# A change to a kernel

A Trainium2 kernel in Tile for eight cores. Each change is traced through the code before it is run; then its result is given, and at the end why.

## The inputs

From the reference program:

~~~python
D_MODEL = 1024
BATCH = 1
SEQ = 512
DEPTH = 1
SSD_EXPAND = 2
D_INNER = SSD_EXPAND * D_MODEL
SSD_HEAD_DIM = 64
SSD_HEADS = D_INNER // SSD_HEAD_DIM
SSD_GROUPS = 8
SSD_STATE = 128
SSD_CONV = 5
SSD_CHUNK = 128
CONV_DIM = D_INNER + 2 * SSD_GROUPS * SSD_STATE
ATTN_HEAD_DIM = 64
ATTN_Q_HEADS = D_MODEL // ATTN_HEAD_DIM
ATTN_KV_HEADS = 4
ATTN_WIDTH = ATTN_Q_HEADS * ATTN_HEAD_DIM
KV_WIDTH = ATTN_KV_HEADS * ATTN_HEAD_DIM
WINDOW = 128
BLOCK = 128
N_BUCKETS = 32
MAX_DISTANCE = 128
D_FF = 4 * D_MODEL
EPS = 1e-6
IN_SPLITS = (D_INNER, CONV_DIM, 2 * SSD_HEADS, ATTN_WIDTH, KV_WIDTH, KV_WIDTH, 2 * D_MODEL)
N_IN = sum(IN_SPLITS)
kernel_name = 'hybrid_ssd_swa_encoder'
_drawn_inputs = setup_float32
def setup_float32(seed: int = 0) -> dict:
    key = jax.random.key(0)
    ks = jax.random.split(key, 24)
    f32 = jnp.float32
    nrm = lambda k, shape, s: jax.random.normal(k, shape, f32) * s
    gain = lambda k, shape: 1.0 + 0.05 * jax.random.normal(k, shape, f32)
    dt0 = jnp.exp(jax.random.uniform(ks[10], (DEPTH, 2, SSD_HEADS), f32, math.log(1e-3), math.log(1e-1)))
    return {
        'x': jax.random.normal(ks[0], (BATCH, SEQ, D_MODEL), f32),
        'pre_mix_norm': gain(ks[1], (DEPTH, D_MODEL)),
        'w_in': nrm(ks[2], (DEPTH, D_MODEL, N_IN), D_MODEL ** -0.5),
        'b_gate': nrm(ks[3], (DEPTH, 2 * D_MODEL), 0.1),
        'conv_w': nrm(ks[4], (DEPTH, SSD_CONV, 1, CONV_DIM), SSD_CONV ** -0.5),
        'conv_b': nrm(ks[5], (DEPTH, CONV_DIM), 0.02),
        'dt_bias': dt0 + jnp.log(-jnp.expm1(-dt0)),
        'a_log': jnp.log(jax.random.uniform(ks[6], (DEPTH, 2, SSD_HEADS), f32, 1.0, 16.0)),
        'd_skip': gain(ks[7], (DEPTH, SSD_HEADS)),
        'ssd_norm': gain(ks[8], (DEPTH, D_INNER)),
        'w_ssd_out': nrm(ks[9], (DEPTH, D_INNER, D_MODEL), D_INNER ** -0.5),
        'attn_sink': nrm(ks[11], (DEPTH, ATTN_Q_HEADS), 0.5),
        'rel_bias_table': nrm(ks[12], (N_BUCKETS, ATTN_Q_HEADS), 0.5),
        'w_attn_out': nrm(ks[13], (DEPTH, ATTN_WIDTH, D_MODEL), ATTN_WIDTH ** -0.5),
        'w_o': nrm(ks[14], (DEPTH, D_MODEL, D_MODEL), D_MODEL ** -0.5),
        'post_mix_norm': gain(ks[15], (DEPTH, D_MODEL)),
        'pre_mlp_norm': gain(ks[16], (DEPTH, D_MODEL)),
        'w_mlp_in': nrm(ks[17], (DEPTH, D_MODEL, D_FF), D_MODEL ** -0.5),
        'w_mlp_out': nrm(ks[18], (DEPTH, D_FF, D_MODEL), D_FF ** -0.5),
        'post_mlp_norm': gain(ks[19], (DEPTH, D_MODEL)),
    }
def setup_float32(seed=0):
    import zlib
    import numpy as np
    out = dict(_drawn_inputs(seed))
    spreads = {}
    factors = {'d_skip': 3.011, 'attn_sink': 8.0, 'conv_b': 2.76}
    for name, (base, spread) in spreads.items():
        noise = np.random.default_rng([zlib.crc32(name.encode()), seed]).standard_normal(out[name].shape)
        drawn = base * np.exp(spread * noise) if base else spread * noise
        out[name] = __import__('jax').numpy.asarray(drawn.astype(out[name].dtype))
    for name, factor in factors.items():
        out[name] = (out[name] * factor).astype(out[name].dtype)
    return out
def setup_inputs():
    return {k: jnp.asarray(v).astype(jnp.bfloat16) for k, v in setup_float32(0).items()}
~~~

## The kernel

This version passes the check below. Lines that stand in the diff are not repeated here, as marked.

~~~python
from concourse import mybir
import concourse.bass as bass
import numpy as np
import ml_dtypes
BF = mybir.dt.bfloat16
F32 = mybir.dt.float32
OP = mybir.AluOpType
AF = mybir.ActivationFunctionType
AX = mybir.AxisListType
ALL = ("core_a", "core_b", "hbm")
NEG = -1e30
EPS = 1e-6
W_X, W_B, W_C, W_DT, W_Q, W_K, W_V, W_G = 2048, 4096, 5120, 6144, 6208, 7232, 7488, 7744
BUCKET_START = [0, 1, 2, 3, 4, 5, 6, 7, 8, 12, 16, 23, 32, 46, 64, 91]
def input_shard_spec():
    return {
        "w_mlp_in": (None, None, ALL),
        "w_mlp_out": (None, ALL, None),
        "ssd_norm": (None, ALL),
        "d_skip": (None, ALL),
        "rel_bias_table": (None, ALL),
        "attn_sink": (None, ALL),
        "dt_bias": (None, None, ALL),
        "a_log": (None, None, ALL),
    }
def _constants():
    i = np.arange(128)
    ident = np.eye(128)
    upper = (i[:, None] <= i[None, :]).astype(np.float64)
    lower = (i[:, None] >= i[None, :]).astype(np.float64)
    mask_f = np.where(i[None, :] >= i[:, None], 0.0, NEG)
    mask_b = np.where(i[None, :] <= i[:, None], 0.0, NEG)
    ones = np.ones((128, 128))
    sel = np.zeros((128, 8, 128))
    for dh in range(8):
        sel[dh, dh, :] = 1.0
        sel[8 + dh, dh, :] = 1.0
    ind = np.zeros((128, 8, 4))
    for hl in range(2):
        for c in range(4):
            for dh in range(8):
                ind[hl * 32 + c * 8 + dh, dh, c] = 1.0
    hot = np.zeros((128, 512))
    for m in range(511):
        rel = m - 255
        n = abs(rel)
        if n > 128:
            hot[32, m] = NEG
        else:
            b = max(k for k in range(16) if BUCKET_START[k] <= n)
            hot[b + (16 if rel > 0 else 0), m] = 1.0
    parts = [ident, upper, lower, mask_f, mask_b, ones, ones / 256.0, ones / 1024.0,
             sel.reshape(128, -1), ind.reshape(128, -1), hot]
    offs, at = [], 0
    for p in parts:
        offs.append((at, at + p.shape[1]))
        at += p.shape[1]
    return np.concatenate(parts, 1).astype(ml_dtypes.bfloat16), offs
def kernel(tc, ins, outs):
    nc = tc.nc
    V, S, G, T = nc.vector, nc.scalar, nc.gpsimd, nc.tensor
    GROUP = [list(range(8))]
    pid = nc.partition_id()
    consts, offs = _constants()
    cdram = nc.inline_tensor(consts, name="consts")
    x = ins["x"][0]
    w_in = ins["w_in"][0].rearrange("(k p) c -> p k c", p=128)
    with tc.sbuf_pool(name="sb", bufs=1) as sb, \
            tc.sbuf_pool(name="wk", bufs=2) as wk, \
            tc.psum_pool(name="pm", bufs=4) as pm, \
            tc.psum_pool(name="pt", bufs=2) as pt, \
            tc.psum_pool(name="pa", bufs=2) as pa, \
            tc.tile_pool(name="dr", bufs=1, space=bass.MemoryType.DRAM) as dr:
        def mm(shape=(128, 512), dt=F32):
            return pm.tile(list(shape), dt, name="mm")
        def tp(shape, dt=BF):
            return pt.tile(list(shape), dt, name="tp")
        def at(shape=(128, 512), dt=F32):
            return pa.tile(list(shape), dt, name="at")
        xh = sb.tile([128, 2, 4, 1024], BF, name="xh", tag="a16")
        xt, hn = xh[:, 0], xh[:, 1]
# ... lines 82 to 88 stand in the diff
        sel = C(8).rearrange("p (d s) -> p d s", d=8)
        ind = C(9).rearrange("p (d c) -> p d c", d=8)
        hot = C(10)
        prow = sb.tile([128, 128], BF, name="prow")
        G.memset(prow[:], 0.0)
        cw = ins["conv_w"][0, :, 0, :]
# ... lines 95 to 112 stand in the diff
        wz = sb.tile([128, 8, 256], BF, name="wz", tag="w4b")
        wg = sb.tile([128, 8, 2, 128], BF, name="wg", tag="w4c")
        wq = sb.tile([128, 8, 128], BF, name="wq")
        wkk = sb.tile([128, 8, 2, 64], BF, name="wkk")
        wvd = sb.tile([128, 8, 72], BF, name="wvd")
# ... lines 118 to 148 stand in the diff
        w1h = [sb.tile([128, 8, 256], BF, name="w1h%d" % i, tag="w4" + "ab"[i]) for i in range(2)]
        w2 = sb.tile([128, 4, 1024], BF, name="w2")
        def bulk(out, name):
            nc.sync.dma_start(out=out, in_=ins[name][0].rearrange("(k p) c -> p k c", p=128))
        bulk(wao[:], "w_attn_out")
        bulk(wso[:], "w_ssd_out")
        bulk(wo[:], "w_o")
        for i in range(2):
            nc.sync.dma_start(out=w1h[i][:], in_=ins["w_mlp_in"][0].rearrange("(k p) c -> p k c", p=128)[:, :, 256 * i:256 * i + 256])
# ... lines 158 to 191 stand in the diff
                V.tensor_scalar(out=dg[:, t, k, :], in0=ident, scalar1=pf[:, 5 * t + k:5 * t + k + 1],
                                scalar2=None, op0=OP.mult)
        bgh = sb.tile([128, 2], F32, name="bgh")
# ... lines 195 to 261 stand in the diff
        V.scalar_tensor_tensor(out=dtv[:], in0=dtr[:], scalar=0.0, in1=dtl[:], op0=OP.max, op1=OP.add)
        ea = sm("ea", F32, (128, 8))
        S.activation(ea[:], small[:, 8:16], AF.Exp)
        av, ah, al = sm("av"), sm("ah", BF), sm("al", BF)
        V.scalar_tensor_tensor(out=av[:], in0=dtv[:], scalar=-1.0, in1=ea[:].unsqueeze(1).broadcast_to([128, 4, 8]), op0=OP.mult, op1=OP.mult)
        V.tensor_copy(ah[:], av[:])
        V.tensor_tensor(out=al[:], in0=av[:], in1=ah[:], op=OP.subtract)
        dtm, lndt = sm("dtm"), sm("lndt")
        V.tensor_scalar(out=dtm[:], in0=dtv[:], scalar1=1e-18, scalar2=None, op0=OP.max)
        S.activation(lndt[:], dtm[:], AF.Ln)
        csp = tp([128, 2, 4, 8], F32)
        for d, tri in ((0, upper), (1, lower)):
            for n, src in enumerate((ah, al)):
                T.matmul(csp[:, 0, :, 4 * d:4 * d + 4], tri, src[:, :, 4 * d:4 * d + 4], start=n == 0, stop=n == 1)
        for n, src in enumerate((ah, al)):
            T.matmul(csp[:, 1], ones1, src[:], start=n == 0, stop=n == 1)
        cs = sm("cs", F32, (128, 2, 4, 8))
        V.tensor_copy(cs[:], csp[:])
        cshl = sm("cshl", BF, (128, 4, 16))
        V.tensor_copy(cshl[:, :, 0:8], cs[:, 0])
        V.tensor_tensor(out=cshl[:, :, 8:16], in0=cs[:, 0], in1=cshl[:, :, 0:8], op=OP.subtract)
        sbias, bhl = sm("sbias"), sm("bhl", BF, (128, 2, 4, 8))
        V.tensor_tensor(out=sbias[:], in0=lndt[:], in1=cs[:, 0], op=OP.subtract)
        V.tensor_copy(bhl[:, 0], sbias[:])
        V.tensor_tensor(out=bhl[:, 1], in0=sbias[:], in1=bhl[:, 0], op=OP.subtract)
        wsum, wexp, dec = sm("wsum"), sm("wexp", BF), sm("dec")
        V.tensor_tensor(out=wsum[:], in0=sbias[:], in1=cs[:, 1], op=OP.add)
        S.activation(wexp[:], wsum[:], AF.Exp)
        S.activation(dec[:], cs[:, 1], AF.Exp)
        crp = tp([16, 4, 128])
        for c in range(4):
            T.transpose(crp[:, c, :], cshl[:, c, :], ident)
        csr = sm("csr", BF, (16, 512))
        V.tensor_copy(csr[:], crp[:].rearrange("p a b -> p (a b)"))
        brp = tp([64, 128])
# ... lines 297 to 302 stand in the diff
            for t in range(3):
                T.transpose(xp[:, t, :], xc[:, t, c * 128:(c + 1) * 128], ident)
            V.tensor_copy(xtok[:, c], xp[:])
        xw = sb.tile([128, 4, 2, 4, 64], BF, name="xw")
        for c in range(4):
            for d in range(2):
                if (d == 0 and c == 3) or (d == 1 and c == 0):
                    continue
                G.tensor_tensor(out=xw[:, c, d], in0=xtok[:, c, 0:2, :].rearrange("p a (b f) -> p (a b) f", b=2),
                                in1=wexp[:, c, 4 * d:4 * d + 4].unsqueeze(2).broadcast_to([128, 4, 64]), op=OP.mult)
        cbp = mm((128, 4, 128))
        for c in range(4):
            T.matmul(cbp[:, c, :], xc[:, 2, c * 128:(c + 1) * 128], xc[:, 3, c * 128:(c + 1) * 128], start=True, stop=True)
        cbs = sb.tile([128, 512], BF, name="cbs")
        S.copy(cbs[:], cbp[:].rearrange("p a b -> p (a b)"))
        hst = sb.tile([128, 2, 4, 256], BF, name="hst")
        for d in range(2):
            order = [0, 1, 2] if d == 0 else [3, 2, 1]
            nxt = 1 if d == 0 else -1
            for n, c in enumerate(order):
                sp = mm((128, 256))
                T.matmul(sp[:], xtok[:, c, 2, :], xw[:, c, d].rearrange("p a b -> p (a b)"), start=True, stop=True)
                if n == 0:
                    V.tensor_copy(hst[:, d, c + nxt, :], sp[:])
                else:
                    tmp = wk.tile([128, 256], F32, name="stmp")
                    V.tensor_tensor(out=tmp[:].rearrange("p (a b) -> p a b", a=4),
# ... lines 330 to 389 stand in the diff
                k0, k1 = max(b - 1, 0), min(b + 1, 3)
                nk = k1 - k0 + 1
                lo = 129 if b == 0 else 0
                wd = nk * 128 + 1
                q0 = 0 if b == 0 else 1
                sp = at((128, 385))
                T.matmul(sp[:, 0:wd], ident, bias[:, a, lo:lo + wd], start=True, stop=False)
                T.matmul(sp[:, q0:q0 + nk * 128], qT[64 * a:64 * a + 64, b * 128:(b + 1) * 128],
                         kT[64 * a:64 * a + 64, k0 * 128:(k1 + 1) * 128], start=False, stop=True)
                nm = wk.tile([128, 1], F32, name="nm")
                V.tensor_reduce(out=nm[:], in_=sp[:, 0:wd], axis=AX.X, op=OP.max, negate=True)
                p = wk.tile([128, 385], BF, name="p")
                den = wk.tile([128, 1], F32, name="den")
                S.activation(p[:, 0:wd], sp[:, 0:wd], AF.Exp, bias=nm[:], accum_out=den[:])
                rv = wk.tile([128, 1], F32, name="rv")
                V.reciprocal(rv[:], den[:])
                pn = wk.tile([128, 384], BF, name="pn")
                V.tensor_scalar(out=pn[:, 0:nk * 128], in0=p[:, q0:q0 + nk * 128], scalar1=rv[:], scalar2=None, op0=OP.mult)
                pp = tp([128, 3, 128])
                for k in range(nk):
                    T.transpose(pp[:, k, :], pn[:, k * 128:(k + 1) * 128], ident)
                pT = wk.tile([128, 3, 128], BF, name="pT")
                V.tensor_copy(pT[:, 0:nk, :], pp[:, 0:nk, :])
                for k in range(nk):
# ... lines 414 to 419 stand in the diff
            with tc.collective(replica_groups=GROUP, shared_outs=[dst], sems=1) as cc:
                (rsem,) = cc.sems
                inc = cc.remote_dma_broadcast_einops(dst, src, remote_sem=rsem, rearrange="R p S f -> S p R f")
                cc.wait_inc(rsem, inc, acquire=[dst])
        def fl(t):
            return t[:].rearrange("p s a f -> p s (a f)")
        a2a(fl(recvA), fl(sendA))
        a2a(fl(recvY), fl(sendY))
        xop = tp([128, 8, 64])
        for k in range(8):
            T.transpose(xop[:, k, :], xo[:, k * 128:(k + 1) * 128], ident[0:64, 0:64])
        xoT = sb.tile([128, 8, 64], BF, name="xoT")
        V.tensor_copy(xoT[:], xop[:])
        pat = mm((128, 8, 64))
        for j in range(8):
            for k in range(8):
                T.matmul(pat[:, j, :], wao[:, k, j * 128:(j + 1) * 128], recvA[:, k, 0, :], start=k == 0, stop=k == 7)
        ga = sb.tile([128, 8, 64], F32, name="ga", tag="f0")
        V.scalar_tensor_tensor(out=ga[:], in0=recvA[:, :, 2, :], scalar=1.0, in1=pat[:], op0=OP.add, op1=OP.mult)
        pss = mm((128, 8, 64))
        for j in range(8):
            for k in range(16):
                T.matmul(pss[:, j, :], wso[:, k, j * 128:(j + 1) * 128], recvY[:, k // 2, k % 2, :], start=k == 0, stop=k == 15)
        gs = sb.tile([128, 8, 64], F32, name="gs", tag="f1")
        V.scalar_tensor_tensor(out=gs[:], in0=recvA[:, :, 1, :], scalar=1.0, in1=pss[:], op0=OP.add, op1=OP.mult)
        mT = sb.tile([128, 8, 64], BF, name="mT")
        V.tensor_tensor(out=mT[:], in0=gs[:], in1=ga[:], op=OP.add)
        pmx = mm((128, 8, 64))
        for j in range(8):
            for k in range(8):
                T.matmul(pmx[:, j, :], wo[:, k, j * 128:(j + 1) * 128], mT[:, k, :], start=k == 0, stop=k == 7)
# ... lines 451 to 457 stand in the diff
                T.matmul(vps[:], ones1024, q[:, j, :], start=j == 0, stop=j == 7)
            l = sb.tile([128, 64], F32, name=name + "l")
            rr = sb.tile([128, 64], F32, name=name + "r")
            S.activation(l[:], vps[:], AF.Ln, bias=eps[:])
            S.activation(rr[:], l[:], AF.Exp, scale=-0.5)
            return rr[:].unsqueeze(1).broadcast_to([128, 8, 64])
        g2h = sb.tile([128, 8], F32, name="g2h")
        V.tensor_scalar(out=g2h[:], in0=pf[:, G2:G2 + 8], scalar1=0.5, scalar2=None, op0=OP.mult)
        r2 = rms(pmx[:], 0.5, "n2")
        t2 = sb.tile([128, 8, 64], F32, name="t2", tag="f0")
        V.tensor_tensor(out=t2[:], in0=pmx[:], in1=g2h[:].unsqueeze(2).broadcast_to([128, 8, 64]), op=OP.mult)
        V.tensor_tensor(out=t2[:], in0=t2[:], in1=r2, op=OP.mult)
        x2 = sb.tile([128, 8, 64], F32, name="x2")
        V.tensor_tensor(out=x2[:], in0=t2[:], in1=xoT[:], op=OP.add)
        r3 = rms(x2[:], 1.0, "n3")
        t3 = sb.tile([128, 8, 64], F32, name="t3", tag="f1")
        V.tensor_tensor(out=t3[:], in0=x2[:], in1=gbc(G3), op=OP.mult)
        h2 = sb.tile([128, 512], BF, name="h2")
        V.tensor_tensor(out=h2[:].rearrange("p (j f) -> p j f", j=8), in0=t3[:], in1=r3, op=OP.mult)
        late = sb.tile([128, 2, 8, 512], BF, name="late", tag="c16")
        hall = late[:, 0]
        with tc.collective(replica_groups=GROUP, shared_outs=[hall], sems=1) as cc:
            (rsem,) = cc.sems
            inc = cc.remote_dma_broadcast_einops(hall, h2[:], remote_sem=rsem, repeat="R p f -> S p R f")
            cc.wait_inc(rsem, inc, acquire=[hall])
        hv = hall.rearrange("p r (j f) -> p r j f", j=8)
        hid = sb.tile([128, 4, 512], BF, name="hid", tag="u4")
        for f in range(4):
            ps = mm((128, 8, 64))
            for k in range(8):
                T.matmul(ps[:], w1h[f // 2][:, k, (f % 2) * 128:(f % 2) * 128 + 128], hv[:, :, k, :], start=k == 0, stop=k == 7)
            rl = wk.tile([128, 512], BF, name="rl")
            S.activation(rl[:], ps[:].rearrange("p a b -> p (a b)"), AF.Relu)
            V.tensor_tensor(out=hid[:, f, :], in0=rl[:], in1=rl[:], op=OP.mult)
        sendF = sb.tile([128, 8, 8, 64], BF, name="sendF", tag="b8")
        for j in range(8):
            ps = mm()
            for f in range(4):
                T.matmul(ps[:], w2[:, f, j * 128:(j + 1) * 128], hid[:, f, :], start=f == 0, stop=f == 3)
            if j % 2 == 0:
                S.copy(sendF[:, :, j, :], ps[:].rearrange("p (s f) -> p s f", s=8))
            else:
                V.tensor_copy(sendF[:, :, j, :], ps[:].rearrange("p (s f) -> p s f", s=8))
        recvF = late[:, 1].rearrange("p r (a b) -> p r a b", a=8)
        a2a(late[:, 1], fl(sendF))
        pf2 = mm()
        for r in range(8):
            T.matmul(pf2[:], ident, recvF[:, r].rearrange("p a b -> p (a b)"), start=r == 0, stop=r == 7)
        pfv = pf2[:].rearrange("p (a b) -> p a b", a=8)
        r4 = rms(pfv, 1.0, "n4")
        t4 = sb.tile([128, 8, 64], F32, name="t4", tag="f0")
        V.tensor_tensor(out=t4[:], in0=pfv, in1=gbc(G4), op=OP.mult)
        V.tensor_tensor(out=t4[:], in0=t4[:], in1=r4, op=OP.mult)
        o = sb.tile([128, 8, 64], BF, name="o")
        V.tensor_tensor(out=o[:], in0=t4[:], in1=x2[:], op=OP.add)
        op_ = tp([128, 4, 128])
        o2 = sb.tile([128, 4, 2, 64], BF, name="o2")
        V.tensor_copy(o2[:], o[:].rearrange("p (b a) f -> p a b f", b=2))
        for a in range(4):
            T.transpose(op_[:, a, :], o2[:, a].rearrange("p b f -> p (b f)"), ident)
        ot = sb.tile([128, 512], BF, name="ot")
        V.tensor_copy(ot[:], op_[:].rearrange("p a b -> p (a b)"))
        oall = sb.tile([128, 8, 512], BF, name="oall", tag="d32")
        with tc.collective(replica_groups=GROUP, shared_outs=[oall[:]], sems=1) as cc:
            (rsem,) = cc.sems
            inc = cc.remote_dma_broadcast_einops(oall[:], ot[:], remote_sem=rsem, repeat="R p f -> S p R f")
            cc.wait_inc(rsem, inc, acquire=[oall[:]])
# ... lines 525 to 527 stand in the diff
~~~

## The check

Each version is built for the chip and then run in the instruction-level simulator with its race detector on. The run must end, and the outputs must be finite and agree with the reference within bounds. A version can fail by a data race, a semaphore race, a deadlock, NaN or inf, wrong values, a read of memory that it has not written, or a refusal by the build. The simulator fills memory that was never written with NaN and refuses most reads of bytes that still belong to an earlier tile. Tile gives a tile its slot at its first write; tiles of one tag take their slots in the order in which the code first writes them, while other ready work may be reordered; a deadlock over slots is found when the kernel is built. The race detector takes semaphore waits and drains, with what follows from them, as order. Queue order serves between TensorE's matmuls and transposes, except in the row-tile case below; on another engine it does not order a compute instruction's write after an earlier compute instruction's read, whatever the distance. It also counts as data races, when nothing orders them, two engines on one PSUM bank and 32-partition quadrant, reads included; two matmuls from different row tiles of one tiling mode into one bank and quadrant; and two Pool instructions in which different Q7 cores both read or both write the same 16 partitions, the cores being counted from each operand's start partition. A wait on an engine's compute instruction covers its earlier compute instructions. Most reads of SBUF or PSUM bytes last written under another tensor's name are refused, padding included.

## Change 1, to the kernel above

~~~diff
--- before.py
+++ after.py
@@ -82,7 +82,7 @@
         for t in range(4):
             nc.sync.dma_start(out=xt[:, t, :], in_=x[t * 128:(t + 1) * 128, :])
         cst = sb.tile([128, consts.shape[1]], BF, name="cst")
-        S.dma_start(out=cst[:], in_=cdram[:])
+        S.dma_start(out=cst[:, 0:128], in_=cdram[:, 0:128])
         def C(n):
             return cst[:, offs[n][0]:offs[n][1]]
         ident, upper, lower, mask_f, mask_b, ones1, ones256, ones1024 = (C(n) for n in range(8))
@@ -95,18 +95,20 @@
         cb = ins["conv_b"][0]
         def rows(ap, k):
             return ap.rearrange("(k p) -> k p", k=k)
-        S.dma_start(out=prow[28:36, :], in_=rows(ins["pre_mix_norm"][0], 8))
+        g1r = sb.tile([8, 128], BF, name="g1r")
+        S.dma_start(out=g1r[:], in_=rows(ins["pre_mix_norm"][0], 8))
+        S.dma_start(out=cst[:, 128:], in_=cdram[:, 128:])
         ch_off = [pid * 256, pid * 256 + 128, pid * 128 + 2048, pid * 128 + 3072]
         for t in range(4):
-            S.dma_start(out=prow[5 * t:5 * t + 5, :], in_=cw[:, bass.ds(ch_off[t], 128)])
-        S.dma_start(out=prow[20:22, :], in_=rows(cb[bass.ds(pid * 256, 256)], 2))
-        S.dma_start(out=prow[22:23, :], in_=rows(cb[bass.ds(pid * 128 + 2048, 128)], 1))
-        S.dma_start(out=prow[23:24, :], in_=rows(cb[bass.ds(pid * 128 + 3072, 128)], 1))
-        S.dma_start(out=prow[24:26, :], in_=rows(ins["ssd_norm"][0], 2))
-        S.dma_start(out=prow[26:28, :], in_=ins["b_gate"][0].rearrange("(h c) -> h c", h=2)[:, bass.ds(pid * 128, 128)])
-        S.dma_start(out=prow[36:44, :], in_=rows(ins["post_mix_norm"][0], 8))
-        S.dma_start(out=prow[44:52, :], in_=rows(ins["pre_mlp_norm"][0], 8))
-        S.dma_start(out=prow[52:60, :], in_=rows(ins["post_mlp_norm"][0], 8))
+            G.dma_start(out=prow[5 * t:5 * t + 5, :], in_=cw[:, bass.ds(ch_off[t], 128)])
+        G.dma_start(out=prow[20:22, :], in_=rows(cb[bass.ds(pid * 256, 256)], 2))
+        G.dma_start(out=prow[22:23, :], in_=rows(cb[bass.ds(pid * 128 + 2048, 128)], 1))
+        G.dma_start(out=prow[23:24, :], in_=rows(cb[bass.ds(pid * 128 + 3072, 128)], 1))
+        G.dma_start(out=prow[24:26, :], in_=rows(ins["ssd_norm"][0], 2))
+        G.dma_start(out=prow[26:28, :], in_=ins["b_gate"][0].rearrange("(h c) -> h c", h=2)[:, bass.ds(pid * 128, 128)])
+        G.dma_start(out=prow[36:44, :], in_=rows(ins["post_mix_norm"][0], 8))
+        G.dma_start(out=prow[44:52, :], in_=rows(ins["pre_mlp_norm"][0], 8))
+        G.dma_start(out=prow[52:60, :], in_=rows(ins["post_mlp_norm"][0], 8))
         wx = sb.tile([128, 8, 256], BF, name="wx", tag="w4a")
         wb = sb.tile([128, 8, 128], BF, name="wb", tag="w2b")
         wc = sb.tile([128, 8, 128], BF, name="wc", tag="w2c")
@@ -118,31 +120,31 @@
         kvh = pid // 2
         def wload(out, col, n):
             nc.sync.dma_start(out=out, in_=w_in[:, :, bass.ds(col, n)])
+        for d in range(2):
+            wload(wvd[:, :, 64 + 4 * d:68 + 4 * d], pid * 4 + (W_DT + 32 * d), 4)
+        wload(wvd[:, :, 0:64], kvh * 64 + W_V, 64)
         wload(wx[:], pid * 256 + W_X, 256)
         wload(wb[:], pid * 128 + W_B, 128)
         wload(wc[:], pid * 128 + W_C, 128)
-        for d in range(2):
-            wload(wvd[:, :, 64 + 4 * d:68 + 4 * d], pid * 4 + (W_DT + 32 * d), 4)
-        wload(wvd[:, :, 0:64], kvh * 64 + W_V, 64)
+        wload(wq[:], pid * 128 + W_Q, 128)
+        wload(wkk[:, :, 0, :], kvh * 64 + W_K, 64)
         wload(wz[:], pid * 256, 256)
         for h in range(2):
             wload(wg[:, :, h, :], pid * 128 + (W_G + 1024 * h), 128)
-        wload(wq[:], pid * 128 + W_Q, 128)
-        wload(wkk[:, :, 0, :], kvh * 64 + W_K, 64)
         small = sb.tile([128, 16], BF, name="small")
-        S.dma_start(out=small[:, 0:8].rearrange("p (d r) -> p d r", d=2), in_=ins["dt_bias"][0].unsqueeze(0).broadcast_to([128, 2, 4]))
-        S.dma_start(out=small[:, 8:16].rearrange("p (d r) -> p d r", d=2), in_=ins["a_log"][0].unsqueeze(0).broadcast_to([128, 2, 4]))
+        G.dma_start(out=small[:, 0:8].rearrange("p (d r) -> p d r", d=2), in_=ins["dt_bias"][0].unsqueeze(0).broadcast_to([128, 2, 4]))
+        G.dma_start(out=small[:, 8:16].rearrange("p (d r) -> p d r", d=2), in_=ins["a_log"][0].unsqueeze(0).broadcast_to([128, 2, 4]))
         dsk = sb.tile([128, 2], BF, name="dsk")
         dsv = ins["d_skip"][0].rearrange("(h j) -> j h", j=2)
         for j in range(2):
-            S.dma_start(out=dsk[64 * j:64 * j + 64, :], in_=dsv[j:j + 1, :].broadcast_to([64, 2]))
+            G.dma_start(out=dsk[64 * j:64 * j + 64, :], in_=dsv[j:j + 1, :].broadcast_to([64, 2]))
         snk = sb.tile([128, 2], BF, name="snk")
-        S.dma_start(out=snk[:], in_=ins["attn_sink"][0:1, :].broadcast_to([128, 2]))
+        G.dma_start(out=snk[:], in_=ins["attn_sink"][0:1, :].broadcast_to([128, 2]))
         tab = sb.tile([64, 2], BF, name="tab")
         G.memset(tab[32:33, :], 1.0)
-        S.dma_start(out=tab[0:32, :], in_=ins["rel_bias_table"][:, :])
+        G.dma_start(out=tab[0:32, :], in_=ins["rel_bias_table"][:, :])
         xo = sb.tile([64, 1024], BF, name="xo")
-        S.dma_start(out=xo[:], in_=x[bass.ds(pid * 64, 64), :])
+        G.dma_start(out=xo[:], in_=x[bass.ds(pid * 64, 64), :])
         wao = sb.tile([128, 8, 1024], BF, name="wao", tag="c16")
         wso = sb.tile([128, 16, 1024], BF, name="wso", tag="d32")
         wo = sb.tile([128, 8, 1024], BF, name="wo", tag="a16")
@@ -158,34 +160,58 @@
         bulk(w2[:], "w_mlp_out")
         eps = sb.tile([128, 1], F32, name="eps")
         V.memset(eps[:], EPS)
+        sched = tc.manual_schedule(engines={mybir.EngineType.Activation})
+        sched.__enter__()
+        S.preload_act_table_set("natural_log_exp_and_others")
+        warm = sb.tile([128, 512], BF, name="warm")
+        V.memset(warm[:], 0.0)
+        wps = at()
+        for i in range(12):
+            T.matmul(wps[:], warm[:, 0:128], warm[:], start=True, stop=True)
         ss = sb.tile([128, 4], F32, name="ss")
         rs = sb.tile([128, 4], F32, name="rs")
         lnv = sb.tile([128, 4], F32, name="lnv")
         hT = sb.tile([128, 8, 512], BF, name="hT", tag="b8")
         hp = [mm((128, 2, 512), BF) for _ in range(4)]
         for t in range(4):
-            junk = wk.tile([128, 1024], BF, name="junk")
-            if t % 2 == 0:
+            for k in range(8):
+                T.transpose(hp[k // 2][:, k % 2, t * 128:(t + 1) * 128], xt[:, t, k * 128:(k + 1) * 128], ident)
+            if t < 2:
+                junk = wk.tile([128, 1024], BF, name="junk")
                 S.activation(junk[:], xt[:, t, :], AF.Square, accum_out=ss[:, t:t + 1])
-            else:
-                V.scalar_tensor_tensor(out=junk[:], in0=xt[:, t, :], scalar=1.0, in1=xt[:, t, :],
-                                       op0=OP.mult, op1=OP.mult, accum_out=ss[:, t:t + 1])
-            S.activation(lnv[:, t:t + 1], ss[:, t:t + 1], AF.Ln, bias=eps[:], scale=1.0 / 1024)
-            S.activation(rs[:, t:t + 1], lnv[:, t:t + 1], AF.Exp, scale=-0.5)
-            V.tensor_scalar(out=hn[:, t, :], in0=xt[:, t, :], scalar1=rs[:, t:t + 1], scalar2=None, op0=OP.mult)
-            for k in range(8):
-                T.transpose(hp[k // 2][:, k % 2, t * 128:(t + 1) * 128], hn[:, t, k * 128:(k + 1) * 128], ident)
+        gps = tp([128, 8])
+        T.transpose(gps[:], g1r[:], ident[0:8, 0:8])
+        g1f = sb.tile([128, 8], F32, name="g1f")
+        V.tensor_copy(g1f[:], gps[:])
         pps = tp([128, 128])
         T.transpose(pps[:], prow[:], ident)
         pf = sb.tile([128, 64], F32, name="pf")
         V.tensor_copy(pf[:], pps[:, 0:64])
         CW, CB_, NW, BG, G1, G2, G3, G4 = 0, 20, 24, 26, 28, 36, 44, 52
         for k in range(8):
-            g = pf[:, G1 + k:G1 + k + 1]
+            g = g1f[:, k:k + 1]
             if k % 2 == 0:
                 S.activation(hT[:, k, :], hp[k // 2][:, k % 2, :], AF.Copy, scale=g)
             else:
                 V.tensor_scalar(out=hT[:, k, :], in0=hp[k // 2][:, k % 2, :], scalar1=g, scalar2=None, op0=OP.mult)
+        for t in range(2, 4):
+            junk = wk.tile([128, 1024], BF, name="junk")
+            if t == 3:
+                S.activation(junk[:], xt[:, t, :], AF.Square, accum_out=ss[:, t:t + 1])
+            else:
+                V.scalar_tensor_tensor(out=junk[:], in0=xt[:, t, :], scalar=1.0, in1=xt[:, t, :],
+                                       op0=OP.mult, op1=OP.mult, accum_out=ss[:, t:t + 1])
+        S.activation(lnv[:], ss[:], AF.Ln, bias=eps[:], scale=1.0 / 1024)
+        S.activation(rs[:], lnv[:], AF.Exp, scale=-0.5)
+        rsh = sb.tile([128, 2, 4], BF, name="rsh")
+        V.tensor_copy(rsh[:, 0], rs[:])
+        V.tensor_tensor(out=rsh[:, 1], in0=rs[:], in1=rsh[:, 0], op=OP.subtract)
+        rbp = at((128, 4, 128))
+        for t in range(4):
+            for n in range(2):
+                T.matmul(rbp[:, t, :], rsh[:, n, t:t + 1].broadcast_to([128, 128]), ident, start=n == 0, stop=n == 1)
+        rbc = sb.tile([128, 512], F32, name="rbc")
+        V.tensor_copy(rbc[:], rbp[:].rearrange("p a b -> p (a b)"))
         dg = sb.tile([128, 4, 5, 128], BF, name="dg")
         for t in range(4):
             for k in range(5):
@@ -195,67 +221,23 @@
         V.tensor_scalar(out=bgh[:], in0=pf[:, BG:BG + 2], scalar1=0.5, scalar2=None, op0=OP.mult)
         dskf = sb.tile([128, 2], F32, name="dskf")
         V.tensor_copy(dskf[:], dsk[:])
-        tabb = sb.tile([64, 2, 128], BF, name="tabb")
-        V.tensor_copy(tabb[0:33], tab[0:33, :].unsqueeze(2).broadcast_to([33, 2, 128]))
-        scr = dr.tile([2, 128, 512], BF, name="scr")
-        vec = sb.tile([128, 2, 512], BF, name="vec", tag="v2")
-        bias = sb.tile([128, 2, 386], BF, name="bias")
-        for a in range(2):
-            bps = at()
-            T.matmul(bps[:], tabb[0:33, a, :], hot[0:33, :], start=True, stop=True)
-            S.copy(vec[:, a, :], bps[:])
-            S.dma_start(out=scr[a], in_=vec[:, a, :])
-            flat = scr[a].flatten()
-            S.dma_start(out=bias[:, a, 1:385],
-                        in_=flat[127:127 + 128 * 511].rearrange("(p f) -> p f", f=511)[:, 0:384])
-            V.tensor_copy(bias[:, a, 0:1], snk[:, a:a + 1])
-            V.tensor_copy(bias[:, a, 385:386], snk[:, a:a + 1])
         def proj(lhs):
             ps = mm()
             for k in range(8):
                 T.matmul(ps[:], lhs(k), hT[:, k, :], start=k == 0, stop=k == 7)
             return ps
-        ucv = sb.tile([128, 4, 516], BF, name="ucv", tag="u4")
-        G.memset(ucv[:], 0.0)
-        xc = sb.tile([128, 4, 512], BF, name="xc")
-        conv_lhs = [lambda k: wx[:, k, 0:128], lambda k: wx[:, k, 128:256], lambda k: wb[:, k, :], lambda k: wc[:, k, :]]
-        for t in range(4):
-            ps = proj(conv_lhs[t])
-            if t % 2 == 0:
-                S.copy(ucv[:, t, 2:514], ps[:])
-            else:
-                V.tensor_copy(ucv[:, t, 2:514], ps[:])
         vps = mm((128, 4, 128))
         for t in range(4):
             for k in range(8):
                 T.matmul(vps[:, t, 0:72], hT[:, k, t * 128:(t + 1) * 128], wvd[:, k, :], start=k == 0, stop=k == 7)
-        for t in range(4):
-            cps = mm()
-            for k in range(5):
-                T.matmul(cps[:], dg[:, t, k, :], ucv[:, t, k:k + 512], start=k == 0, stop=k == 4)
-            S.activation(xc[:, t, :], cps[:], AF.Silu, bias=pf[:, CB_ + t:CB_ + t + 1])
-        zs = sb.tile([128, 2, 512], BF, name="zs")
-        for t in range(2):
-            ps = proj(lambda k: wz[:, k, t * 128:(t + 1) * 128])
-            S.activation(zs[:, t, :], ps[:], AF.Silu)
-        sendA = sb.tile([128, 8, 3, 64], BF, name="sendA")
-        for t in range(2):
-            ps = proj(lambda k: wg[:, k, t, :])
-            S.activation(sendA[:, :, 1 + t, :], ps[:].rearrange("p (s f) -> p s f", s=8), AF.Tanh,
-                         bias=bgh[:, t:t + 1], scale=0.5)
+        vd = sb.tile([128, 4, 72], F32, name="vd")
+        V.tensor_tensor(out=vd[:], in0=vps[:, :, 0:72], in1=rs[:].unsqueeze(2).broadcast_to([128, 4, 72]), op=OP.mult)
         vt = sb.tile([128, 4, 64], BF, name="vt")
-        V.tensor_copy(vt[:], vps[:, :, 0:64])
-        V.tensor_copy(wkk[:, :, 1, :], wkk[:, :, 0, :])
-        qT = sb.tile([128, 512], BF, name="qT")
-        kT = sb.tile([128, 512], BF, name="kT")
-        ps = proj(lambda k: wq[:, k, :])
-        S.activation(qT[:], ps[:], AF.Copy, scale=0.125)
-        ps = proj(lambda k: wkk[:, k, :, :].rearrange("p a b -> p (a b)"))
-        V.tensor_copy(kT[:], ps[:])
+        V.tensor_copy(vt[:], vd[:, :, 0:64])
         def sm(name, dt=F32, shape=(128, 4, 8)):
             return sb.tile(list(shape), dt, name=name)
         dtr, dta, dte, dtl, dtv = sm("dtr"), sm("dta"), sm("dte"), sm("dtl"), sm("dtv")
-        V.tensor_tensor(out=dtr[:], in0=vps[:, :, 64:72], in1=small[:, 0:8].unsqueeze(1).broadcast_to([128, 4, 8]), op=OP.add)
+        V.tensor_tensor(out=dtr[:], in0=vd[:, :, 64:72], in1=small[:, 0:8].unsqueeze(1).broadcast_to([128, 4, 8]), op=OP.add)
         V.scalar_tensor_tensor(out=dta[:], in0=dtr[:], scalar=-1.0, in1=dtr[:], op0=OP.mult, op1=OP.min)
         S.activation(dte[:], dta[:], AF.Exp)
         S.activation(dtl[:], dte[:], AF.Ln, bias=1.0)
@@ -297,6 +279,59 @@
         T.transpose(brp[:], bhl[:].rearrange("p a b c -> p (a b c)"), ident)
         biasr = sm("biasr", BF, (64, 128))
         V.tensor_copy(biasr[:], brp[:])
+        Es = sb.tile([128, 8, 512], BF, name="Es")
+        ecs = sb.tile([128, 8, 384], BF, name="ecs")
+        for r in range(4):
+            for d in range(2):
+                dh = 4 * d + r
+                lo = 128 if d == 0 else 0
+                ep = at((128, 384))
+                T.matmul(ep[:], sel[0:16, dh, :], csr[:, lo:lo + 384], start=True, stop=True)
+                S.activation(ecs[:, dh, :], ep[:], AF.Exp)
+                dp = at()
+                T.matmul(dp[:], sel[0:16, dh, :], csr[:], start=True, stop=False)
+                T.matmul(dp[:].rearrange("p (c l) -> p c l", c=4), biasr[:],
+                         ind[0:64, dh, :].unsqueeze(2).broadcast_to([64, 4, 128]), start=False, stop=False)
+                T.matmul(dp[:].rearrange("p (c l) -> p c l", c=4), ident,
+                         (mask_f if d == 0 else mask_b).unsqueeze(1).broadcast_to([128, 4, 128]), start=False, stop=True)
+                S.activation(Es[:, dh, :], dp[:], AF.Exp)
+            G.tensor_tensor(out=Es[:, r, :], in0=Es[:, r, :], in1=Es[:, 4 + r, :], op=OP.add)
+        ucv = sb.tile([128, 4, 516], BF, name="ucv", tag="u4")
+        G.memset(ucv[:], 0.0)
+        xc = sb.tile([128, 4, 512], BF, name="xc")
+        conv_lhs = [lambda k: wx[:, k, 0:128], lambda k: wx[:, k, 128:256], lambda k: wb[:, k, :], lambda k: wc[:, k, :]]
+        for t in range(4):
+            ps = proj(conv_lhs[t])
+            V.tensor_tensor(out=ucv[:, t, 2:514], in0=ps[:], in1=rbc[:], op=OP.mult)
+        for t in (2, 3, 0, 1):
+            cps = mm()
+            for k in range(5):
+                T.matmul(cps[:], dg[:, t, k, :], ucv[:, t, k:k + 512], start=k == 0, stop=k == 4)
+            S.activation(xc[:, t, :], cps[:], AF.Silu, bias=pf[:, CB_ + t:CB_ + t + 1])
+        V.tensor_copy(wkk[:, :, 1, :], wkk[:, :, 0, :])
+        qT = sb.tile([128, 512], BF, name="qT")
+        kT = sb.tile([128, 512], BF, name="kT")
+        ps = proj(lambda k: wq[:, k, :])
+        V.scalar_tensor_tensor(out=qT[:], in0=ps[:], scalar=0.125, in1=rbc[:], op0=OP.mult, op1=OP.mult)
+        ps = proj(lambda k: wkk[:, k, :, :].rearrange("p a b -> p (a b)"))
+        V.tensor_tensor(out=kT[:], in0=ps[:], in1=rbc[:], op=OP.mult)
+        S.preload_act_table_set("natural_log_exp_and_others")
+        tabb = sb.tile([64, 2, 128], BF, name="tabb")
+        V.tensor_copy(tabb[0:33], tab[0:33, :].unsqueeze(2).broadcast_to([33, 2, 128]))
+        scr = dr.tile([2, 128, 512], BF, name="scr")
+        vec = sb.tile([128, 2, 512], BF, name="vec", tag="v2")
+        bias = sb.tile([128, 2, 386], BF, name="bias")
+        for a in range(2):
+            bps = at()
+            T.matmul(bps[:], tabb[0:33, a, :], hot[0:33, :], start=True, stop=True)
+            V.tensor_copy(vec[:, a, :], bps[:])
+            nc.sync.dma_start(out=scr[a], in_=vec[:, a, :])
+            flat = scr[a].flatten()
+            nc.sync.dma_start(out=bias[:, a, 1:385],
+                        in_=flat[127:127 + 128 * 511].rearrange("(p f) -> p f", f=511)[:, 0:384])
+            V.tensor_copy(bias[:, a, 0:1], snk[:, a:a + 1])
+            V.tensor_copy(bias[:, a, 385:386], snk[:, a:a + 1])
+        sendA = sb.tile([128, 8, 3, 64], BF, name="sendA")
         xtok = sb.tile([128, 4, 3, 128], BF, name="xtok")
         for c in range(4):
             xp = tp([128, 3, 128])
@@ -330,60 +365,13 @@
                                     in0=hst[:, d, c, :].rearrange("p (a b) -> p a b", a=4),
                                     in1=dec[:, c, 4 * d:4 * d + 4].unsqueeze(2).broadcast_to([128, 4, 64]), op=OP.mult)
                     V.tensor_tensor(out=hst[:, d, c + nxt, :], in0=sp[:], in1=tmp[:], op=OP.add)
-        cwt = sb.tile([128, 8, 384], BF, name="cwt")
-        Ms = sb.tile([128, 4, 512], BF, name="Ms")
         for r in range(4):
-            Es = []
             for d in range(2):
                 dh = 4 * d + r
                 lo = 128 if d == 0 else 0
-                ep = at((128, 384))
-                T.matmul(ep[:], sel[0:16, dh, :], csr[:, lo:lo + 384], start=True, stop=True)
-                ec = wk.tile([128, 384], BF, name="ec")
-                S.activation(ec[:], ep[:], AF.Exp)
-                V.tensor_tensor(out=cwt[:, dh, :], in0=xc[:, 3, lo:lo + 384], in1=ec[:], op=OP.mult)
-                dp = at()
-                T.matmul(dp[:], sel[0:16, dh, :], csr[:], start=True, stop=False)
-                T.matmul(dp[:].rearrange("p (c l) -> p c l", c=4), biasr[:],
-                         ind[0:64, dh, :].unsqueeze(2).broadcast_to([64, 4, 128]), start=False, stop=False)
-                T.matmul(dp[:].rearrange("p (c l) -> p c l", c=4), ident,
-                         (mask_f if d == 0 else mask_b).unsqueeze(1).broadcast_to([128, 4, 128]), start=False, stop=True)
-                E = wk.tile([128, 512], BF, name=f"E{d}")
-                S.activation(E[:], dp[:], AF.Exp)
-                Es.append(E)
-            es = wk.tile([128, 512], BF, name="es")
-            G.tensor_tensor(out=es[:], in0=Es[0][:], in1=Es[1][:], op=OP.add)
-            V.tensor_tensor(out=Ms[:, r, :], in0=es[:], in1=cbs[:], op=OP.mult)
-        u2 = sb.tile([128, 2, 512], BF, name="u2", tag="v2")
-        sq = sb.tile([128, 2, 512], BF, name="sq")
-        for q in range(2):
-            yp = mm()
-            for c in range(4):
-                for j in range(2):
-                    r = 2 * q + j
-                    terms = [(xtok[:, c, q, 64 * j:64 * j + 64], Ms[:, r, c * 128:(c + 1) * 128])]
-                    if c > 0:
-                        terms.append((hst[:, 0, c, 64 * r:64 * r + 64], cwt[:, r, (c - 1) * 128:c * 128]))
-                    if c < 3:
-                        terms.append((hst[:, 1, c, 64 * r:64 * r + 64], cwt[:, 4 + r, c * 128:(c + 1) * 128]))
-                    for n, (l, rr) in enumerate(terms):
-                        T.matmul(yp[64 * j:64 * j + 64, c * 128:(c + 1) * 128], l, rr, start=n == 0, stop=n == len(terms) - 1)
-            u = wk.tile([128, 512], BF, name="u")
-            V.scalar_tensor_tensor(out=u[:], in0=xc[:, q, :], scalar=dskf[:, q:q + 1], in1=yp[:], op0=OP.mult, op1=OP.add)
-            V.tensor_tensor(out=u2[:, q, :], in0=u[:], in1=zs[:, q, :], op=OP.mult)
-            S.activation(sq[:, q, :], u2[:, q, :], AF.Square)
-        vp = mm()
-        for q in range(2):
-            T.matmul(vp[:], ones256, sq[:, q, :], start=q == 0, stop=q == 1)
-        yl = sb.tile([128, 512], F32, name="yl")
-        yr = sb.tile([128, 512], BF, name="yr")
-        S.activation(yl[:], vp[:], AF.Ln, bias=eps[:])
-        S.activation(yr[:], yl[:], AF.Exp, scale=-0.5)
-        sendY = sb.tile([128, 8, 2, 64], BF, name="sendY", tag="w2c")
-        for q in range(2):
-            V.scalar_tensor_tensor(out=sendY[:, :, q, :], in0=u2[:, q, :].rearrange("p (s f) -> p s f", s=8),
-                                   scalar=pf[:, NW + q:NW + q + 1], in1=yr[:].rearrange("p (s f) -> p s f", s=8),
-                                   op0=OP.mult, op1=OP.mult)
+                V.tensor_tensor(out=ecs[:, dh, :], in0=xc[:, 3, lo:lo + 384], in1=ecs[:, dh, :], op=OP.mult)
+            V.tensor_tensor(out=Es[:, r, :], in0=Es[:, r, :], in1=cbs[:], op=OP.mult)
+        cwt, Ms = ecs, Es
         aps = mm()
         for b in range(4):
             for a in range(2):
@@ -414,6 +402,47 @@
                     T.matmul(aps[64 * a:64 * a + 64, b * 128:(b + 1) * 128], vt[:, k0 + k, :], pT[:, k, :],
                              start=k == 0, stop=k == nk - 1)
         S.copy(sendA[:, :, 0, :], aps[:].rearrange("p (s f) -> p s f", s=8))
+        zr = sb.tile([128, 4, 512], BF, name="zr")
+        for t in range(4):
+            ps = proj((lambda k: wz[:, k, t * 128:(t + 1) * 128]) if t < 2 else (lambda k: wg[:, k, t - 2, :]))
+            V.tensor_tensor(out=zr[:, t, :], in0=ps[:], in1=rbc[:], op=OP.mult)
+        zs = sb.tile([128, 2, 512], BF, name="zs")
+        for t in range(2):
+            S.activation(zs[:, t, :], zr[:, t, :], AF.Silu)
+        for t in range(2):
+            S.activation(sendA[:, :, 1 + t, :], zr[:, 2 + t, :].rearrange("p (s f) -> p s f", s=8), AF.Tanh,
+                         bias=bgh[:, t:t + 1], scale=0.5)
+        S.preload_act_table_set("natural_log_exp_and_others")
+        u2 = sb.tile([128, 2, 512], BF, name="u2", tag="v2")
+        sq = sb.tile([128, 2, 512], BF, name="sq")
+        for q in range(2):
+            yp = mm()
+            for c in range(4):
+                for j in range(2):
+                    r = 2 * q + j
+                    terms = [(xtok[:, c, q, 64 * j:64 * j + 64], Ms[:, r, c * 128:(c + 1) * 128])]
+                    if c > 0:
+                        terms.append((hst[:, 0, c, 64 * r:64 * r + 64], cwt[:, r, (c - 1) * 128:c * 128]))
+                    if c < 3:
+                        terms.append((hst[:, 1, c, 64 * r:64 * r + 64], cwt[:, 4 + r, c * 128:(c + 1) * 128]))
+                    for n, (l, rr) in enumerate(terms):
+                        T.matmul(yp[64 * j:64 * j + 64, c * 128:(c + 1) * 128], l, rr, start=n == 0, stop=n == len(terms) - 1)
+            u = wk.tile([128, 512], BF, name="u")
+            V.scalar_tensor_tensor(out=u[:], in0=xc[:, q, :], scalar=dskf[:, q:q + 1], in1=yp[:], op0=OP.mult, op1=OP.add)
+            V.tensor_tensor(out=u2[:, q, :], in0=u[:], in1=zs[:, q, :], op=OP.mult)
+            S.activation(sq[:, q, :], u2[:, q, :], AF.Square)
+        vp = mm()
+        for q in range(2):
+            T.matmul(vp[:], ones256, sq[:, q, :], start=q == 0, stop=q == 1)
+        yl = sb.tile([128, 512], F32, name="yl", tag="f1")
+        yr = sb.tile([128, 512], BF, name="yr")
+        S.activation(yl[:], vp[:], AF.Ln, bias=eps[:])
+        S.activation(yr[:], yl[:], AF.Exp, scale=-0.5)
+        sendY = sb.tile([128, 8, 2, 64], BF, name="sendY", tag="w2c")
+        for q in range(2):
+            V.scalar_tensor_tensor(out=sendY[:, :, q, :], in0=u2[:, q, :].rearrange("p (s f) -> p s f", s=8),
+                                   scalar=pf[:, NW + q:NW + q + 1], in1=yr[:].rearrange("p (s f) -> p s f", s=8),
+                                   op0=OP.mult, op1=OP.mult)
         recvA = sb.tile([128, 8, 3, 64], BF, name="recvA")
         recvY = sb.tile([128, 8, 2, 64], BF, name="recvY", tag="w2b")
         def a2a(dst, src):
@@ -451,7 +480,7 @@
         def gbc(off):
             return pf[:, off:off + 8].unsqueeze(2).broadcast_to([128, 8, 64])
         def rms(src, scale, name):
-            q = sb.tile([128, 8, 64], BF, name=name + "q")
+            q = sb.tile([128, 8, 64], BF, name=name + "q", tag="nq")
             S.activation(q[:], src, AF.Square, scale=scale)
             vps = tp([128, 64], F32)
             for j in range(8):
@@ -525,3 +554,4 @@
         dst = outs[0][0].rearrange("(r t) (b f) -> b t r f", t=64, b=2)
         nc.sync.dma_start(out=dst[0], in_=oall[0:64])
         S.dma_start(out=dst[1], in_=oall[64:128])
+        sched.__exit__(None, None, None)
~~~

### Trace

1. Hunks in order.
- `cst` loads in two column pieces; new `g1r` [8,128] takes `pre_mix_norm`; the other `prow` loads move to Pool.
- `wvd`, `wq`, `wkk` load earlier; the small loads move to Pool.
- ACT goes under `manual_schedule`; `warm`/`wps` are added; `xt` is transposed raw; `g1f`, `rsh`, `rbp`, `rbc` are new.
- Bias, conv, z and gate blocks leave the front; `vd` is new.
- `Es` [128,8,512] and `ecs` [128,8,384] are filled early; conv, q and k follow with `rbc`; bias DMAs move to sync.
- `ecs`/`Es` are updated in place and aliased as `cwt`/`Ms`.
- `zr`, `zs`, gates, `u2` and `sendY` move behind attention; `yl` takes tag `f1`; the rms `q` takes tag `nq`; `sched.__exit__` ends the kernel.

2. Constants. `ident` is `C(0)`, columns 0 to 127, written by the first piece; every other `C(n)` starts at 128 or later, written by the second. All 2592 columns have a writer under the name `cst`.

3. `prow`: do rows 28 to 35 matter now? `G.memset(prow[:], 0.0)` fills them and the only former reader, `g = pf[:, G1 + k...]`, is now `g1f[:, k:k + 1]`. `g1f` comes from `T.transpose(gps[:], g1r[:], ident[0:8, 0:8])`: K=8, output [128,8], even count, unit step. Column k is gain of channels 128k to 128k+127, matching hT block k.

4. Normalisation algebra. Before, hT held x·rs·g. Now `hT[:, k, :]` holds x·g, so each projection must multiply by rs of its token.
- `vps[:, t, 0:72]` has tokens on partitions, times `rs[:]` column t: correct.
- `rbp[:, t, :]`: the stationary operand is column t of `rsh` broadcast, so out[m,n] = sum over k of rsh[k]·ident[k,n] = rs of token 128t+n. The high and low halves add, so rs is nearly fp32. The zero column step lies within the range the FWL row allows.
- conv, `qT` (with 0.125), `kT` and all four `zr` passes multiply by `rbc`. Every `proj` caller is covered. The convolution's zero edges in `ucv` come from the memset, and columns 2 to 513 hold scaled data.

5. PSUM groups. In `rbp`, t=0 runs start then stop before t=1 starts. The Trainium skill's PSUM page says a start clears bits, not data, so t=0's finished sum survives when t=1 clears the bank's bits. The same holds for `vps`. `hp` banks: k=0 is read by ACT and k=1 by DVE in one bank; Tile's bank-level dependencies serialise two engines in one tensor.

6. Slots. `mm` has four: hp0 to hp3, all last read by the hT loop, then `vps`, conv `ps`/`cps`, q, k, `cbp`, state `sp`, `aps`, four z/gate `ps`, `yp`. The longest holder is `aps`, freed by `S.copy(sendA[:, :, 0, :]...)`, before the zr loop in code. `at` has two: `wps` (no reader), `rbp`, ep/dp pairs, `bps`, attention `sp`. First ep/dp trip: ep is read by its Exp, then dp by its own; a middle pair r=2,d=0 and last r=3,d=1 run alike. `tp` tiles each drain before two more start.

7. ACT in code order: can an early ACT instruction need a later one? Square t=0,1; copies of hT on even k; Square t=3; Ln needs `ss` column 2 from DVE, which needs only `xt`. `junk` has two buffers: t=2 takes t=0's, t=3 takes t=1's, both freed by earlier ACT work. Exp/Ln for dt need `vd`, which needs `rs`. Es loops need csr and biasr. Silu needs ucv. `cbs` copy, attention Exp, `sendA` copy, zs, Tanh, Square follow their producers. No backward edge.

8. Sync queue: `w1h1` has tag `w4b`, held by `wz`, whose last reader is now the zr projection behind `aps`; `aps` needs attention, which needs `bias`, loaded by `nc.sync.dma_start` written after the `w1h` loads. Is that a cycle? It is one only if sync must issue in code order. `manual_schedule(engines={mybir.EngineType.Activation})` names ACT alone; on sync the `w1h1` load is unready without a slot, and the ready `scr` and `bias` loads may go first. They use no tag held behind `w1h1`: `vec` is the first `v2` tile. The slot cycle does not form. `wo` needs xh, freed by the Squares and transposes, independent of sync.

9. Other tags. `yl` is first in `f1`, then `gs`, `t3`; yl's reader is the `yr` Exp, which feeds sendY. `u2` follows `vec`, whose scr DMAs precede attention. `n2q`, `n3q`, `n4q` share one slot, and each is read out by its eight matmuls. `sendF` takes `b8` after zr, hT's last reader.

10. In place. `Es[:, r] = Es[:, r] + Es[:, 4 + r]` on Pool is the same-address form, SBUF only, start partition 0. Then `Es[:, r]` times `cbs` on DVE; `Ms[:, r]` uses rows 0 to 3 and `cwt[:, 4 + r]` rows 4 to 7, all written. ecs slices use the same `lo` in both loops.

11. Pool neighbours. Pool DMAs into `prow` wait for its memset. The tab memset starts at partition 32, so core 0 writes partition 32, which core 2 writes in `prow` and `ucv` memsets. Those three likely keep their code order, and waits for the prow DMAs are likely added between. `Es` adds now come before the ucv memset in code, and each waits on ACT. How the builder orders Pool pairs over cores is not printed, so some doubt stays here.

12. Space, 32-byte rounding, bytes per partition.
- a16 16384, cst 5184, prow and g1r 512, w4/w2 tags 16384, wq/wkk/wvd 5248, four small 128, xo 2048, c16 and d32 49152, w2 8192: 103232.
- eps, warm, ss/rs/lnv, b8, g1f/pf/rsh: 9664; total 112896.
- rbc 2048, dg 5120, bgh/dskf 64, vd/vt 1664, sm tiles 3424: 125216.
- Es and ecs 14336, u4 4128, xc 4096, qT/kT 2048, tabb 512, v2 2048, bias 1568: 153952.
- sendA, xtok 6144, xw 4096, cbs 1024, hst 4096, zr/zs/sq 8192, f1/yr 3072: 180576.
- recvA 3072, xoT 1024, f0 2048, mT 1024, g2h 32, nq 1024, six rms 1536, x2 2048, h2/o/o2/ot 4096: 196480.
- wk: 7552 × 2 = 15104. Total 211584.
The Trainium skill's SBUF page gives about 208 KiB: about 1,200 bytes remain. By the same list the old kernel takes 960 fewer, so it fits, narrowly.

13. Operands. `zr`, `ucv`, `qT`, `kT`, `vd` each take one PSUM input and one SBUF input on DVE. Pool touches no PSUM. Pool's DMAs neither transpose nor cast. Preloads name a set with exp and ln; Silu and Tanh get their own loads by the compiler pass.

14. Weighing. No definite fault appears. The riskiest new access is the bias load on sync behind `w1h1`, closed by the manual schedule naming only Activation; the Pool core pairs and the thin space margin come next. The forecast is a pass.

Verdict before the run: it passes the check (chance of passing: 75 in 100).

### Result

The version passed the check.

## Why change 1 passed

A near version produced NaN or inf:

~~~text
concourse.bass_interp.WorkerFailure: Worker process crashed during simulation: 1 (exit code 1), 2 (exit code 1), 3 (exit code 1), 5 (exit code 1), 6 (exit code 1), 8 (exit code 1)
Worker 1 raised bass_rust.NonfiniteError: dt.float32@at_443_set:[[512, 128], [1, 512]]_acted has 2870 nonfinite elements, 4.3792724609375%
(The other workers' errors are in this exception's `raised`, and on stderr.)
~~~

From that version to this one:

~~~diff
--- before.py
+++ after.py
@@ -292,10 +292,8 @@
                 T.matmul(dp[:], sel[0:16, dh, :], csr[:], start=True, stop=False)
                 T.matmul(dp[:].rearrange("p (c l) -> p c l", c=4), biasr[:],
-                         ind[0:64, dh, :].unsqueeze(2).broadcast_to([64, 4, 128]), start=False, stop=True)
+                         ind[0:64, dh, :].unsqueeze(2).broadcast_to([64, 4, 128]), start=False, stop=False)
+                T.matmul(dp[:].rearrange("p (c l) -> p c l", c=4), ident,
+                         (mask_f if d == 0 else mask_b).unsqueeze(1).broadcast_to([128, 4, 128]), start=False, stop=True)
                 S.activation(Es[:, dh, :], dp[:], AF.Exp)
-                ev = Es[:, dh, :].rearrange("p (c l) -> p c l", c=4)
-                sg = 1 if d == 0 else -1
-                G.affine_select(out=ev, in_=ev, compare_op=OP.is_ge, fill=0.0, base=0,
-                                pattern=[[0, 4], [sg, 128]], channel_multiplier=-sg)
             G.tensor_tensor(out=Es[:, r, :], in0=Es[:, r, :], in1=Es[:, 4 + r, :], op=OP.add)
         ucv = sb.tile([128, 4, 516], BF, name="ucv", tag="u4")
~~~

The easiest place to break is the decay exponent in the new `Es` loop. The first two matmuls put cs[l] - cs[s] + ln dt[s] into `dp[s, l]`. `av` is `dtv` times -1 times exp(a_log), so cs falls along a chunk for d = 0. The allowed side, l ≥ s, stays at most near ln dt. The other side grows with the distance and can pass about 88.7, where fp32 exp overflows. For d = 1 it is mirrored.

The last matmul, `ident` against `(mask_f if d == 0 else mask_b)`, adds -1e30 there before `S.activation(Es[:, dh, :], dp[:], AF.Exp)`, so Exp gives 0. It closes the group with `stop=True`.

The near version lacked that matmul and zeroed the masked side later with `G.affine_select`. Its `NonfiniteError` names a float32 `_acted` value of 128 by 512 with 2870 nonfinite elements. That matches the activation's own result, raised before any select; the message does not name the line, but its tensor is an `at` tile of 512 columns, and `dp` is the only such tile that an activation reads; the differing lines are those of its group and its `Es` Exp.

The deciding rule, from the message and the diff: the simulator rejects a nonfinite activation result, even where a later select would overwrite it. On a chip the select might have removed the infs; not run. The kernel before the change had the same mask matmul ahead of its `E` Exp.

The trace in hindsight. The byte total recounts to 211584, with about 1,200 left, and the old kernel does take 960 fewer.

The trace never examined the range of the `Es` exponent: steps 6, 7 and 10 treat those lines only for slots, order and in-place use. So its pass rests on sound checks of other places, and step 14 names the sync bias load as riskiest.

The result settles, for the build and simulator, the narrow space, the sync slot question of step 8 and the Pool core pairs of step 11. Step 8 leaned on the scheduler reordering ready sync work; step 11 guessed at added waits and admitted that the Pool ordering is not printed.

To carry over. When a masked exponential is moved or rewritten, check that the mask is added before Exp and bound the exponent on the masked side, since this simulator rejects a nonfinite activation result even where a later select would overwrite it.
